# A change to a kernel

A Trainium2 kernel in raw Bass. Each change is traced through the code before it is run; then its result is given, and at the end why.

## The inputs

From the reference program:

~~~python
D_MODEL = 1024
BATCH = 1
SEQ = 512
DEPTH = 2
DEC_BATCH = 1
DEC_SEQ = 32
PAST_LEN = 512
CHUNK = 64
Q_BLOCK = 128
N_EVEN = (DEPTH + 1) // 2
N_ODD = DEPTH // 2
A_WIDTH = D_MODEL // 2
A_QK_DIM = 64
A_V_DIM = 2 * A_QK_DIM
A_HEADS = A_WIDTH // A_V_DIM
B_WIDTH = D_MODEL // 2
B_DK = 128
B_HEADS = B_WIDTH // B_DK
B_DV = B_WIDTH // B_HEADS
C_WIDTH = D_MODEL
C_DK = 128
C_DV = 128
C_HEADS = C_WIDTH // C_DK
CONV_W = 4
D_FF = 2816
EVEN_PROJ = 3 * A_WIDTH + 4 * B_WIDTH
ODD_PROJ = 4 * C_WIDTH + 2 * C_HEADS
NORM_EPS = 1e-6
DIFF_NORM_EPS = 1e-5
kernel_name = 'hybrid_streaming_encoder_step'
~~~

The reference program's inputs, by name, type and shape:

~~~text
x_prompt: float32 [1, 512, 1024]
x_sample: float32 [1, 32, 1024]
cache_attn_k: float32 [1, 1, 512, 4, 2, 64]
cache_attn_v: float32 [1, 1, 512, 4, 128]
state_hgrn: float32 [1, 1, 4, 128, 128]
state_delta: float32 [1, 1, 8, 128, 128]
cache_conv: float32 [1, 1, 3, 3072]
ffn1_norm: float32 [2, 1024]
ffn1_w_in: float32 [2, 1024, 5632]
ffn1_w_out: float32 [2, 2816, 1024]
mix_norm: float32 [2, 1024]
ffn2_norm: float32 [2, 1024]
ffn2_w_in: float32 [2, 1024, 5632]
ffn2_w_out: float32 [2, 2816, 1024]
even_w_in: float32 [1, 1024, 3584]
diff_lambda: float32 [1, 4, 64]
diff_norm: float32 [1, 128]
hgrn_lb_logits: float32 [2, 512]
hgrn_norm: float32 [1, 128]
even_w_out: float32 [1, 1024, 1024]
odd_w_in: float32 [1, 1024, 4112]
conv_w: float32 [1, 4, 3072]
delta_A_log: float32 [1, 8]
delta_dt_bias: float32 [1, 8]
delta_norm: float32 [1, 128]
odd_w_out: float32 [1, 1024, 1024]
final_norm: float32 [1024]
~~~

## The kernel

This version passes the check below. Parts that the changes do not touch are left out, as marked.

~~~python
import math
from contextlib import ExitStack
import numpy as np
import concourse.bass as bass
from concourse import mybir
F32 = mybir.dt.float32
F32R = mybir.dt.float32r
I32 = mybir.dt.int32
ACT = mybir.ActivationFunctionType
ALU = mybir.AluOpType
AX_X = mybir.AxisListType.X
ds = bass.ds
P = 128
D = 1024
KT = D // P
SEQ = 512
DEC = 32
T = SEQ + DEC
TOKENS = (slice(0, 288), slice(288, T))
PCOLS = (slice(224, 512), slice(0, T - 288))
# ... lines 21 to 24 left out
UW = 256
# ... lines 26 to 28 left out
KH = KT // 2
# ... lines 30 to 47 left out
        self.sem = ctx.enter_context(nc.semaphore(name))
        self.credit = credit
    def at(self, count):
        value = count + self.credit
        return max(value, 0) if isinstance(value, int) else value
# ... lines 53 to 56 left out
        self.sem, self.credit = sem, credit
# ... lines 58 to 65 left out
def constants():
# ... lines 67 to 82 left out
    return {
        "c_hmask": hmask.reshape(P, LEVELS * HEADS * 64),
        "c_ident": np.eye(P, dtype=np.float32),
# ... lines 86 to 96 left out
        self.nc, self.at, self.end = nc, start, end
# ... lines 98 to 103 left out
def program(nc, io, stop_after=None):
    with ExitStack() as ctx:
        build(nc, ctx, io)
def build(nc, ctx, io):
# ... lines 108 to 115 left out
    def again(first, count):
        return Later(first.sem, first.credit + count)
    x = sb("x", [P, KT, T])
    raw = [sb(f"raw{s}", [P, KT, UW]) for s in range(2)]
    wh = [sb("wh0", [P, KT, UW], F32R)]
    wl = [sb("wl0", [P, KT, UW], F32R)]
    rstd = sb("rstd", [P, T])
    sq = [sb(f"sq{s}", [P, T]) for s in range(2)]
    ident = sb("ident", [P, P])
    ones = sb("ones", [P, P])
    COLS = 7 * KT + 7 * 24 + 8 + 3
    cols = sb("cols", [P, COLS])
    eps = sb("eps", [P, 2])
    adt = sb("adt", [P, 16])
    lamv = sb("lamv", [P, 8])
    pick = sb("pick", [48, 16], F32R)
    ps = ctx.enter_context(nc.psum_tensor("ps", [P, 8, 512], F32))
    gain = lambda n, m: cols[:, m * 7 + n:m * 7 + n + 1]
    gain_at = lambda n, m: cols[:, ds(m * 7 + n, 1)]
    conv_col = lambda ch, r: cols[:, ds(7 * KT + ch * 7 + r, 1)]
# ... lines 136 to 150 left out
    wh.append(base.buf("wh1", [P, KT, UW], F32R))
    wl.append(base.buf("wl1", [P, KT, UW], F32R))
# ... lines 153 to 156 left out
    xh = base.buf("xh", [P, KT, T], F32R)
    xl = base.buf("xl", [P, KT, T], F32R)
# ... lines 159 to 163 left out
    rows_gain = load.buf("rows_gain", [7, D])
# ... lines 165 to 179 left out
    wsum_first = [w.buf(f"wsum_first{i}", [P, 4, KH, P]) for i, w in enumerate(wsum_at)]
# ... lines 181 to 262 left out
    both = lambda where, name: [where.buf(f"{name}{g}", [P, HEADS, BLK]) for g in range(2)]
# ... lines 264 to 294 left out
    hi_done = sig("hi_done", 2)
    lo_done = sig("lo_done", 2)
    unit_done = sig("unit_done", 2)
    in_loaded = sig("in_loaded")
    in2_loaded = sig("in2_loaded")
    late_loaded = sig("late_loaded")
    vec_loaded = sig("vec_loaded")
    consts_set = sig("consts_set")
    xt_done = sig("xt_done")
    cols_psum = sig("cols_psum")
    cols_ready = sig("cols_ready")
# ... lines 306 to 308 left out
    x_ready = sig("x_ready")
    xh_ready = sig("xh_ready")
    xl_ready = sig("xl_ready")
# ... lines 312 to 316 left out
    gate_psum = sig("gate_psum")
# ... lines 318 to 418 left out
    dl_vt = again(hg_vt, NB + 1)
    dl_kt = again(hg_kt, NB + 1)
# ... lines 421 to 441 left out
    dl_o = again(hg_o, NB + 1)
    dl_oc = again(hg_oc, NB + 1)
    dl_osq = again(hg_osq, NB + 1)
    dl_oss = again(hg_sum, NB + 1)
    dl_ort = again(hg_root, NB + 1)
    dl_orc = again(hg_rec, NB + 1)
    dl_on = again(hg_on, NB + 1)
    dl_ot = again(hg_turn, NB + 1)
    dl_og = again(hg_og, NB + 1)
    dl_hi = again(hg_hi, NB + 1)
    dl_lo = again(hg_lo, NB + 1)
# ... lines 453 to 455 left out
    sm_tables = sig("sm_tables")
    sm_psum = again(cols_psum, 2)
    sm_act = again(xt_done, 8)
    sm_dve = again(cols_ready, 2)
    sm_scaled = again(lam_psum, 1)
# ... lines 461 to 467 stand in the diff
    y_dve = again(an_mul, 4)
    y_stored = again(in2_loaded, 16)
    U_FFN = [0, 19, 20, 41]
    U_EVEN = 1
    U_ODD = 21
# ... lines 473 to 475 left out
        def __init__(self, f, at, kind, pair, s=0, part=0):
# ... lines 477 to 515 left out
    outs_before = [7 * (u.seven // 2) + 3 * u.s for u in sevens] + [7 * (len(sevens) // 2)]
    first_seven = [u[2 * LEAD_PAIRS].seven for u in ffns]
    by_raw = {u.raw: u for units in ffns for u in units}
    plain_of = {raw_index(c): c for c in range(42)}
    def entry(op):
        e = op_entry[op]
# ... lines 522 to 528 stand in the diff
        sp.dma_start(rows_lb[:], io["hgrn_lb_logits"]).then_inc(late_loaded.sem, 16)
        for r, name in enumerate(("diff_norm", "hgrn_norm", "delta_norm")):
            sp.dma_start(rows_g3[r:r + 1, :], io[name]).then_inc(late_loaded.sem, 16)
        sp.dma_start(row_lam[:, 0:256], io["diff_lambda"].rearrange("a r d -> a (r d)")).then_inc(late_loaded.sem, 16)
        sp.dma_start(row_lam[:, 256:264], io["delta_A_log"]).then_inc(late_loaded.sem, 16)
        sp.dma_start(row_lam[:, 264:272], io["delta_dt_bias"]).then_inc(late_loaded.sem, 16)
    def split_hi(act, u, slot, kt=KT):
        act.wait_ge(raw_loaded[slot].sem, raw_loaded[slot].at(8 * (raw_index(u) - slot) + 16))
        act.wait_ge(unit_done.sem, unit_done.at(u - 1))
        if u in whole_after_ring:
            act.wait_ge(op_used.sem, op_used.at(whole_after_ring[u]))
        nc.scalar.activation(wh[slot][:, 0:kt, :], raw[slot][:, 0:kt, :], ACT.Copy).then_inc(hi_done.sem, 1)
    def split_lo(dve, u, slot, kt=KT):
        dve.wait_ge(hi_done.sem, hi_done.at(u + 1))
        nc.vector.tensor_tensor(wl[slot][:, 0:kt, :], raw[slot][:, 0:kt, :], wh[slot][:, 0:kt, :].bitcast(F32),
                                ALU.subtract).then_inc(lo_done.sem, 1)
# ... lines 545 to 547 left out
    def mm3(pe_out, slot, k, c, rh, rl, rk, first, last):
        w_hi = wh[slot][:, k, c * P:(c + 1) * P]
        w_lo = wl[slot][:, k, c * P:(c + 1) * P]
        for a, (w, r) in enumerate(((w_hi, rh), (w_hi, rl), (w_lo, rh))):
            for b in range(2):
                ins = nc.tensor.matmul(ps[:, 2 * pe_out + b, PCOLS[b]], w, r[:, rk, TOKENS[b]],
                                       start=first and a == 0, stop=last and a == 2)
        return ins
    def gain_of(n, m):
# ... lines 557 to 567 stand in the diff
    def feed_dve(dve, n, m):
        dve.wait_ge(xh_ready.sem, xh_ready.at(8 * n + m + 1))
        nc.vector.scalar_tensor_tensor(out=tile(xl, m), in0=tile(x, m), scalar=gain_of(n, m),
                                       in1=tile(xh, m).bitcast(F32), op0=ALU.mult,
                                       op1=ALU.subtract).then_inc(xl_ready.sem, 1)
    def feed_pool(pool, n):
# ... lines 574 to 582 left out
    def stats_pe(pe, n):
        pe.wait_ge(ssq_done.sem, ssq_done.at(8 * (n + 1)))
        for b in range(2):
            ins = nc.tensor.matmul(ps[:, 6 + b, PCOLS[b]], ones[:], ssq[:, TOKENS[b]], start=True, stop=True)
        ins.then_inc(ssq_psum.sem, 1)
    def stats_act(act, n):
        act.wait_ge(ssq_psum.sem, ssq_psum.at(n + 1))
        nc.scalar.activation(two(ssq[:]), halves(3), ACT.Sqrt, scale=1.0 / D, bias=eps[:, 0:1]).then_inc(rms_ready.sem, 1)
# ... lines 591 to 593 left out
    def slot_free(pe, n, slot):
        pe.wait_ge(x_ready.sem, x_ready.at(8 * n + 5 + slot))
# ... lines 596 to 622 left out
    def op_split_hi(act, u, i):
# ... lines 624 to 628 left out
        if op in op_first:
            act.wait_ge(unit_done.sem, unit_done.at(op_first[op]))
# ... lines 631 to 637 left out
        nc.vector.tensor_tensor(lo[:, 0:nk, :], op_source(u, i), hi[:, 0:nk, :].bitcast(F32), ALU.subtract).then_inc(op_lo.sem, 1)
    def block3(pe_out, op, nk, rh, rl, rk, first, last):
        w_hi, w_lo = entry(op)
        for k in range(nk):
            for a, (w, r) in enumerate(((w_hi, rh), (w_hi, rl), (w_lo, rh))):
                for b in range(2):
# ... lines 644 to 664 stand in the diff
            if u.s == 0:
                pe.wait_ge(gate_scaled.sem, gate_scaled.at(2 * LEAD_PAIRS * f + 2 * j + c - 1))
            else:
                if j == 0 and c == 1:
                    pe.wait_ge(rms_ready.sem, rms_ready.at(n + 1))
                    if f == 0:
                        pe.wait_ge(cols_ready.sem, cols_ready.at(2))
                        pe.wait_ge(lam_step.sem, lam_step.at(1))
                if j == 0 and f:
                    slot_free(pe, n, 2 + c)
                pe.wait_ge(h_made.sem, h_made.at(2 * FJ * f + 2 * j + c - 1))
            for h in range(2):
                op = u.op + 2 * c + h
                pe.wait_ge(op_lo.sem, op_lo.at(op + 1))
                block3(2 * u.s + c, op, KH, xh, xl, KH * h, h == 0, h == 1).then_inc(op_used.sem, 1)
    def ffn_seven_pe(pe, u, n):
        f = u.f
        first = u.seven == first_seven[f]
        for i, o in enumerate(S_ORDER):
# ... lines 684 to 687 left out
            if i == 0:
                if first:
# ... lines 690 to 694 left out
            elif i == 1 and not first:
# ... lines 696 to 706 left out
            w_hi, w_lo = entry(op)
            bank = S_BANK[i] + (u.s if S_BANK[i] == 0 else 0)
            for k in range(KH):
                for a, (w, r) in enumerate(((w_hi, 7 + o), (w_hi, o), (w_lo, 7 + o))):
# ... lines 711 to 728 left out
    def ffn_last_pe(pe, u, n):
        f, q = u.f, u.pair
        last_up = ffns[f][u.at - q - 1]
        for i, (c, h) in enumerate(last_blocks(u)):
            op = u.op + i
            pe.wait_ge(op_lo.sem, op_lo.at(op + 1))
            if h == 0:
# ... lines 736 to 742 left out
                else:
                    pe.wait_ge(x_ready.sem, x_ready.at(8 * n + 2 * (q - 2) + c + 1))
# ... lines 745 to 780 left out
    def bop_normed(dve, f, n, k):
        first = 6 if k < KH else 4
        nc.vector.scalar_tensor_tensor(out=bopf[:, first:first + 2, k % KH, :], in0=two(x[:, k, :]), scalar=gain(n, k),
                                       in1=two(rstd[:]), op0=ALU.mult, op1=ALU.mult).then_inc(bop_norm.sem, 1)
    def ffn_lead_act(act, f, n):
# ... lines 786 to 796 left out
        if f == 0:
            act.wait_ge(lam_step.sem, lam_step.at(3))
            nc.scalar.activation(lamv[:, 2:4], lamv[:, 0:2], ACT.Exp).then_inc(lam_exp.sem, 1)
# ... lines 800 to 849 left out
    def ffn_lead_dve(dve, f, n):
        g0, units, c0 = 2 * LEAD_PAIRS * f, ffns[f], U_FFN[f]
        def gate(j, c):
            if j == 0 and c == 0:
                dve.wait_ge(gate_psum.sem, gate_psum.at(f + 1))
            elif j == 0:
                dve.wait_ge(unit_done.sem, unit_done.at(c0 + 1))
# ... lines 857 to 961 left out
    def ffn_last_act(act, u, n, next_unit, final):
# ... lines 963 to 968 left out
        for c in range(2):
            feed_act(act, n, 2 * u.pair + c, c, not final)
# ... lines 971 to 979 left out
    def tail_dve(dve, u):
# ... lines 981 to 984 left out
        elif u.kind == "mid":
            x_update(dve, u, 3)
    def x_update(dve, u, c):
        m = 4 * u.pair + c
        dve.wait_ge(op_used.sem, op_used.at(u.op + c + 1))
        if u.part:
            dve.wait_ge(x_part.sem, x_part.at(part_updates(u, m - 7)))
        nc.vector.scalar_tensor_tensor(out=two(x[:, m, :]), in0=halves(2 + c % 2), scalar=0.5, in1=two(x[:, m, :]),
                                       op0=ALU.mult, op1=ALU.add).then_inc(x_part.sem, 1)
    def ffn_seven_dve(dve, u):
        before, pair, outs, side = ffns[u.f][u.at - 1], u.seven // 2, outs_before[u.seven], u.seven % 2
# ... lines 996 to 1032 left out
            dve.wait_ge(block_out.sem, block_out.at(outs + 4))
            nc.vector.tensor_tensor(sq[0][:], sq[0][:], gbuf[0][:], ALU.mult).then_inc(h_made.sem, 1)
    def ffn_mid_dve(dve, u):
        before, v = ffns[u.f][u.at - 1], ffns[u.f][u.at + 1]
        tail_dve(dve, before)
        weight_sum_dve(dve, v, 0)
# ... lines 1039 to 1048 stand in the diff
        x_update(dve, u, 1)
        op_split_lo(dve, v, 4)
        op_split_lo(dve, v, 5)
        x_update(dve, u, 2)
        op_split_lo(dve, v, 6)
    def ffn_last_dve(dve, u, n, next_unit, final):
        f, q = u.f, u.pair
        before = ffns[f][u.at - 1]
# ... lines 1057 to 1063 left out
        elif next_unit is not None:
            split_lo(dve, next_unit, 0)
        for c in range(2):
# ... lines 1067 to 1069 left out
            nc.vector.scalar_tensor_tensor(out=two(x[:, m, :]), in0=halves(2 * u.s + c), scalar=0.5, in1=two(x[:, m, :]),
                                           op0=ALU.mult, op1=ALU.add).then_inc(x_ready.sem, 1)
        for c in range(2):
            m = 2 * q + c
            if final:
                dve.wait_ge(x_ready.sem, x_ready.at(8 * n + m + 1))
                nc.vector.tensor_scalar(yt[:, m, :], x[:, m, :], gain(6, m), None, ALU.mult).then_inc(y_scaled.sem, 1)
            else:
                feed_dve(dve, n, m)
# ... lines 1079 to 1087 left out
    def out_pe(pe, u0, o, parts, rh, rl, n, src_ready, between=None, jj0=0):
        for jj in range(jj0, 2):
            for q in range(2):
                for i, (k0, k1) in enumerate(parts):
# ... lines 1092 to 1094 left out
                    pe.wait_ge(lo_done.sem, lo_done.at(u + 1))
# ... lines 1096 to 1108 left out
                    for c in range(2):
                        if i == 0:
                            pe.wait_ge(x_ready.sem, x_ready.at(8 * n + 4 * jj + 2 * q + c - 3))
# ... lines 1112 to 1117 left out
                    last.then_inc(unit_done.sem, 1)
    def hgrn_part(pe, slot, rh, rl):
        for b in range(2):
            pe.wait_ge(hg_lo.sem, hg_lo.at(3 if b == 0 else 5))
            for c in range(2):
                for k in range(KT // 2, KT):
                    w_hi, w_lo = wh[slot][:, k, c * P:(c + 1) * P], wl[slot][:, k, c * P:(c + 1) * P]
                    for a, (w, r) in enumerate(((w_hi, rh), (w_hi, rl), (w_lo, rh))):
                        last = nc.tensor.matmul(ps[:, 2 * c + b, PCOLS[b]], w, r[:, k, TOKENS[b]],
                                                start=False, stop=k == KT - 1 and a == 2)
                if b == 1:
                    last.then_inc((res_psum if c == 0 else unit_done).sem, 1)
    def out_act(act, u0, parts, n, end, split_made=False):
        final = end
        def pair(jj, q, end):
# ... lines 1133 to 1136 left out
            for c in range(2):
                feed_act(act, n, 4 * jj + 2 * q + c, c, not final)
# ... lines 1139 to 1141 left out
    def out_dve(dve, u0, o, parts, n, scale, end, split_made=False):
        final = end
        def pair(jj, q, end):
            for i in range(len(parts)):
                step = q * len(parts) + i
                if not (end and q == 1 and i == len(parts) - 1) and not (split_made and jj == 0 and q == 0):
                    split_lo(dve, u0 + 2 * len(parts) * jj + step + 1, (step + 1) % 2, next_kt(parts, i))
            for c in range(2):
# ... lines 1150 to 1152 left out
                else:
                    dve.wait_ge(unit_done.sem, unit_done.at(u0 + len(parts) * (2 * jj + q + 1)))
                nc.vector.scalar_tensor_tensor(out=two(tile(x, m)), in0=halves(2 * q + c), scalar=scale,
                                               in1=two(tile(x, m)), op0=ALU.mult, op1=ALU.add).then_inc(x_ready.sem, 1)
            if final:
                for c in range(2):
                    m = 4 * jj + 2 * q + c
                    dve.wait_ge(x_ready.sem, x_ready.at(8 * n + m + 1))
                    nc.vector.tensor_scalar(yt[:, m, :], x[:, m, :], gain(6, m), None, ALU.mult).then_inc(y_scaled.sem, 1)
            else:
                for c in range(2):
                    feed_dve(dve, n, 4 * jj + 2 * q + c)
# ... lines 1165 to 1167 left out
    def raw_free(sp, index):
        if index < 2:
            return
        if index - 2 in plain_of:
            sp.wait_ge(lo_done.sem, lo_done.at(plain_of[index - 2] + 1))
# ... lines 1173 to 1209 left out
    def even_tile_done(eng, tp):
        if tp % 2 == 0:
            eng.wait_ge(proj_c0.sem, proj_c0.at(tp // 2 + 1))
        else:
            eng.wait_ge(unit_done.sem, unit_done.at(U_EVEN + tp // 2 + 1))
# ... lines 1215 to 1229 left out
    def att_act_steps(act, h):
# ... lines 1231 to 1252 left out
        def first():
# ... lines 1254 to 1256 left out
            nc.scalar.activation(qdec[0:64, 0:DEC], att[0:64, h, SEQ:T], ACT.Copy)
            nc.scalar.activation(qdec[64:P, DEC:2 * DEC], att[64:P, h, SEQ:T], ACT.Copy).then_inc(qd_ready.sem, 1)
# ... lines 1259 to 1267 left out
            for i, dst in enumerate((kd, vd)):
# ... lines 1269 to 1273 left out
        def second():
# ... lines 1275 to 1279 left out
            nc.scalar.activation(att[:, h, 0:SEQ], ps[:, 7, :], ACT.Copy).then_inc(o_copied.sem, 1)
            copy_pt(4)
            act.wait_ge(tr_psum.sem, tr_psum.at(TR * h + TR))
            nc.scalar.activation(att[:, h, SEQ:T], ps[:, 6, 0:DEC], ACT.Copy).then_inc(tr_copied.sem, 1)
            act.wait_ge(tr_copied.sem, tr_copied.at(TR * h + TR))
            act.wait_ge(o_copied.sem, o_copied.at(h + 1))
            nc.scalar.activation(att[:, 4 + h, :], att[:, h, :], ACT.Square).then_inc(an_sq.sem, 1)
        return first, second
    def att_dve_steps(dve, h, evac):
# ... lines 1289 to 1295 left out
        def softmax_in(b):
# ... lines 1297 to 1302 left out
            if b == NB:
                for i, (lo, hi) in enumerate(((0, PAST), (PAST, PAST + DEC))):
# ... lines 1305 to 1319 left out
        def combine(b):
            dve.wait_ge(p_exp.sem, p_exp.at(5 * h + b + 1))
            p, w, c0 = b % 2, width(b), 14 * h + 3 * b
            if b == NB:
                nc.vector.reciprocal(smax[0][0:2 * DEC, 6:7], smax[0][0:2 * DEC, 4:5]).then_inc(comb.sem, 1)
                dve.wait_ge(comb.sem, comb.at(c0 + 1))
                nc.vector.tensor_tensor(smax[0][0:2 * DEC, 7:8], smax[0][0:2 * DEC, 6:7], lamv[0:2 * DEC, 5:6], ALU.mult).then_inc(comb.sem, 1)
# ... lines 1327 to 1331 left out
            nc.vector.tensor_scalar(smax[p][:, 7:8], smax[p][:, 7:8], lamv[:, 4:5], None, ALU.mult).then_inc(comb.sem, 1)
# ... lines 1333 to 1337 left out
        def first(j):
            softmax_in(0)
            vn_copy()
            split_lo(dve, U_EVEN + j + 1, (j + 1) % 2)
# ... lines 1342 to 1349 left out
        def second(j):
            combine(2)
            combine(3)
            split_lo(dve, U_EVEN + j + 1, (j + 1) % 2)
# ... lines 1354 to 1357 left out
        return first, second
    def att_pe_steps(pe, h):
# ... lines 1360 to 1362 left out
        def keys():
            pe.wait_ge(proj_out.sem, proj_out.at(pos(9 if h < 2 else 11) + 1))
            bank6(0)
            for b in range(NB):
                ins = nc.tensor.transpose(ps[:, 6, b * P:(b + 1) * P], ks[:, b * P:(b + 1) * P], ident[:])
            ins.then_inc(tr_psum.sem, 1)
        def vals():
            bank6(1)
            for b in range(NB):
                ins = nc.tensor.transpose(ps[:, 6, b * P:(b + 1) * P], vs[:, b * P:(b + 1) * P], ident[:])
            ins.then_inc(tr_psum.sem, 1)
        def sample_kv():
            bank6(2)
            nc.tensor.transpose(ps[0:DEC, 6, 0:P], ks[:, SEQ:T], ident[:])
            nc.tensor.transpose(ps[0:DEC, 6, P:2 * P], vs[:, SEQ:T], ident[:]).then_inc(tr_psum.sem, 1)
        def past_keys():
            bank6(3)
            pe.wait_ge(pk_loaded.sem, pk_loaded.at(16 * h + 16))
            for b in range(NB):
                ins = nc.tensor.transpose(ps[:, 6, b * P:(b + 1) * P], pks[:, b, :], ident[:])
            ins.then_inc(tr_psum.sem, 1)
        def scores(b):
            pe.wait_ge(biased.sem, biased.at(10 * h + 2 * b))
            if b == NB:
# ... lines 1387 to 1389 left out
                nc.tensor.matmul(ps[0:2 * DEC, 5, 0:DEC], qdec[:], ks[:, SEQ:T], start=True, stop=True).then_inc(sc_psum.sem, 1)
# ... lines 1391 to 1395 left out
        def transpose_p(b):
            pe.wait_ge(p_ready.sem, p_ready.at(5 * h + b + 1))
            bank6(4 + b)
            if b == NB:
                for kb in range(NB):
                    nc.tensor.transpose(ps[:, 6, kb * 2 * DEC:(kb + 1) * 2 * DEC], scd[:, kb * P:(kb + 1) * P], ident[0:64, 0:64])
                nc.tensor.transpose(ps[0:DEC, 6, NB * 2 * DEC:(NB + 1) * 2 * DEC], scd[:, PAST:PAST + DEC],
                                    ident[0:64, 0:64]).then_inc(tr_psum.sem, 1)
                return
            for kb in range(b + 1):
                ins = nc.tensor.transpose(ps[:, 6, kb * P:(kb + 1) * P], sc[b % 2][:, 0, kb * P:(kb + 1) * P], ident[:])
# ... lines 1407 to 1462 left out
    def even_proj_pe(pe, n):
# ... lines 1464 to 1483 left out
        for j in range(14):
            pe.wait_ge(lo_done.sem, lo_done.at(U_EVEN + j + 1))
            for c in range(2):
# ... lines 1487 to 1490 left out
                for q in range(4):
                    for k in (2 * q, 2 * q + 1):
                        if tp == 0:
                            pe.wait_ge(xl_ready.sem, xl_ready.at(8 * n + k + 1))
                        last = mm3(c, j % 2, k, c, xh, xl, k, k == 0, k == KT - 1)
                    if q == 3:
                        last.then_inc((proj_c0 if c == 0 else unit_done).sem, 1)
# ... lines 1498 to 1508 left out
    def even_proj_act(act, n):
# ... lines 1510 to 1514 left out
        for j in range(14):
# ... lines 1516 to 1520 left out
            if j == FIRST + 8:
                act.wait_ge(an_psum.sem, an_psum.at(1))
                nc.scalar.activation(two(an_row), halves(2, 4), ACT.Sqrt, scale=1.0 / P, bias=eps[0:4, 1:2]).then_inc(an_rms.sem, 1)
# ... lines 1524 to 1529 left out
            if j == FIRST + 9:
                for h in range(HEADS):
                    act.wait_ge(an_mul.sem, an_mul.at(h + 1))
                    nc.scalar.activation(mixh[:, h, :], att[:, 8 + h, :], ACT.Copy, scale=lamv[:, 6:7]).then_inc(an_hi.sem, 1)
# ... lines 1534 to 1538 left out
    def even_proj_dve(dve, n):
# ... lines 1540 to 1563 left out
        for h in range(HEADS):
            first, second = att_dve_steps(dve, h, evac)
# ... lines 1566 to 1626 left out
        def bank(self, i, m, rows=None):
# ... lines 1628 to 1636 left out
    def hgrn_pool(pool):
        pool.wait_ge(hg_prep.sem, hg_prep.at(3 + 2 * HEADS))
        pool.wait_ge(att_mixed.sem, att_mixed.at(HEADS))
        pool.wait_ge(unit_done.sem, unit_done.at(U_EVEN + 14))
# ... lines 1641 to 1651 left out
    def hgrn_act(act):
# ... lines 1653 to 1659 left out
        def out(hg):
# ... lines 1661 to 1663 left out
            nc.scalar.activation(hs[hg.a][0:hg.n], hg.rows(), ACT.Square).then_inc(hg_osq.sem, 1)
        def root(hg):
            act.wait_ge(hg_sum.sem, hg_sum.at(hg.turn))
            nc.scalar.activation(hroot[0:hg.n, hg.a, :], hsum[0:hg.n, hg.a, :], ACT.Sqrt, scale=1.0 / P,
                                 bias=eps[0:hg.n, 0:1]).then_inc(hg_root.sem, 1)
# ... lines 1669 to 1689 left out
    def hgrn_dve(dve):
        dve.wait_ge(hg_tables.sem, hg_tables.at(32))
        dve.wait_ge(hg_gate.sem, hg_gate.at(4))
        dve.wait_ge(unit_done.sem, unit_done.at(U_EVEN + 14))
        for hg in hchains:
            nc.vector.tensor_tensor(hq[hg.a][:], hg.tokens(hb, 0), hg.total(0), ALU.mult).then_inc(hg_q0.sem, 1)
        for hg in hchains:
            dve.wait_ge(hg_dg.sem, hg_dg.at(hg.a + 1))
            nc.vector.tensor_tensor(hs[hg.a][0:hg.n, :, 0:hg.n], hg.bank(hg.a, hg.n),
                                    ident[0:hg.n, 0:hg.n].unsqueeze(1).broadcast_to([hg.n, HEADS, hg.n]), ALU.mult).then_inc(hg_s0.sem, 1)
# ... lines 1700 to 1867 left out
    def odd_proj_pe(pe, n):
# ... lines 1869 to 1872 left out
        def tile_part(i, s, c, k0, k1):
            for k in range(k0, k1):
                if i == 0:
                    pe.wait_ge(xl_ready.sem, xl_ready.at(8 * n + k + 1))
# ... lines 1877 to 1909 left out
        for v in range(16):
            s = v % 2
            pe.wait_ge(lo_done.sem, lo_done.at(U_ODD + v + 1))
            for c in range(2):
# ... lines 1914 to 1923 left out
                last.then_inc((proj_c0 if c == 0 else unit_done).sem, 1)
# ... lines 1925 to 2012 left out
    def conv_dve(dve, n):
        def tile_ready(i):
            if i % 2 == 0:
                dve.wait_ge(proj_c0.sem, proj_c0.at(I_ODD // 2 + i // 2 + 1))
            else:
                dve.wait_ge(unit_done.sem, unit_done.at(U_ODD + i // 2 + 1))
        def conv_tile(i):
# ... lines 2020 to 2025 left out
            nc.vector.tensor_tensor(pre[c][:, 6 + SEQ:PADT], flat[:, PAT + SEQ:PAT + T], rstd[:, SEQ:T], ALU.mult).then_inc(proj_out.sem, 1)
# ... lines 2027 to 2080 left out
    def conv_act(act, n):
        def conv_silu(i):
            act.wait_ge(tap.sem, tap.at(3 * i + 3))
            nc.scalar.activation(db[:, i, 0:SEQ], cacc[i % 2][:, 0:SEQ], ACT.Silu)
            nc.scalar.activation(db[:, i, SEQ:T], cacc[i % 2][:, SEQ + 3:SEQ + 3 + DEC], ACT.Silu).then_inc(conv_done.sem, 1)
        def square(i):
            act.wait_ge(conv_done.sem, conv_done.at(i + 1))
            act.wait_ge(l2_psum.sem, l2_psum.at(max(0, i // 2 - 1)))
            nc.scalar.activation(l2q[i % 4][:], db[:, i, :], ACT.Square).then_inc(l2_sq.sem, 1)
        def first_tap(i):
            act.wait_ge(proj_out.sem, proj_out.at(I_ODD + i + 1))
            nc.scalar.activation(cacc[i % 2][:], pre[i % 2][:, 0:PADT - 3], ACT.Copy,
                                 scale=cols[:, 7 * KT + 7 * i:7 * KT + 7 * i + 1]).then_inc(tap0.sem, 1)
# ... lines 2094 to 2096 left out
        def tail_out(r):
# ... lines 2098 to 2100 left out
            act.dma_start(io["conv_prompt"][0, 0, :, D * r:D * r + D], trow[r][0:3, :]).then_inc(tail_stored.sem, 16)
            act.dma_start(io["conv_sample"][0, 0, :, D * r:D * r + D], trow[r][3:6, :]).then_inc(tail_stored.sem, 16)
        for v in range(16):
# ... lines 2104 to 2120 left out
            if v == 10:
                act.wait_ge(l2_psum.sem, l2_psum.at(8))
                nc.scalar.activation(two(l2r), halves(3, 16), ACT.Sqrt, scale=1.0, bias=eps[0:16, 0:1]).then_inc(l2_rt.sem, 1)
# ... lines 2124 to 2163 left out
    def bank(g, i, n, rows=P):
        return ps[0:rows, 4 * g + i, 0:HEADS * n].rearrange("p (h t) -> p h t", h=HEADS)
    ODD_GAIN = cols[:, G3 + 2:G3 + 3]
    def onorm_root(act, dp):
        act.wait_ge(dl_oss.sem, dl_oss.at(dp.e(1)))
        nc.scalar.activation(ort[0:dp.n, dp.b, :], oss[0:dp.n, dp.b, :], ACT.Sqrt, scale=1.0 / P,
                             bias=eps[0:dp.n, 0:1]).then_inc(dl_ort.sem, 1)
# ... lines 2171 to 2304 left out
    def sample_act(act, step):
# ... lines 2306 to 2331 left out
        if step == "o":
            after_psum(act, "o")
            nc.scalar.activation(sO[:], sbank(1, 0), ACT.Copy).then_inc(sm_act.sem, 1)
            nc.scalar.activation(sSq[:], sbank(1, 0), ACT.Square).then_inc(sm_act.sem, 1)
# ... lines 2336 to 2338 left out
        if step == "root":
            after_act(act, "ssc")
            nc.scalar.activation(sSq[:], sSq[:], ACT.Sqrt, scale=1.0 / P, bias=eps[:, 0:1]).then_inc(sm_act.sem, 1)
        if step == "hi":
            after_dve(act, "og")
            nc.scalar.activation(mixh[:, :, SEQ:T], by_head(sO), ACT.Copy, scale=ODD_GAIN).then_inc(sm_act.sem, 1)
# ... lines 2345 to 2354 left out
    def sample_dve(dve, step):
# ... lines 2356 to 2411 left out
        if step == "on":
# ... lines 2413 to 2417 left out
            nc.vector.tensor_tensor(by_head(sO), by_head(sO), dgate[:, :, SEQ:T], ALU.mult).then_inc(sm_dve.sem, 1)
# ... lines 2419 to 2422 left out
    def sample_keys(pool):
        pool.wait_ge(unit_done.sem, unit_done.at(U_ODD + 16))
# ... lines 2425 to 2431 left out
    def delta_act(act, dl, dp):
# ... lines 2433 to 2459 left out
        for l in range(1, dl.levels):
# ... lines 2461 to 2471 left out
            if dp and l == back:
                nc.scalar.activation(touch[:, 0:1], eps[:, 0:1], ACT.Exp)
# ... lines 2474 to 2481 left out
        for g in GROUPS:
            act.wait_ge(dl_oc.sem, dl_oc.at(dl.e(g)))
            act.wait_ge(dl_ks.sem, dl_ks.at(dl.e(g)))
            nc.scalar.activation(dl.rows(1, g), dl.rows(2, g), ACT.Square).then_inc(dl_osq.sem, 1)
    def delta_pool(pool, dl):
# ... lines 2487 to 2499 left out
        eye = ident[0:n, 0:n].unsqueeze(1).broadcast_to([n, HEADS, n])
# ... lines 2501 to 2516 left out
    def delta_dve(dve, dl, dp):
# ... lines 2518 to 2523 left out
        eye = ident[0:n, 0:n].unsqueeze(1).broadcast_to([n, HEADS, n])
# ... lines 2525 to 2592 left out
    def delta_pe(pe, dl, dp):
# ... lines 2594 to 2607 left out
        for g in GROUPS:
            pe.wait_ge(dl_r.sem, dl_r.at(dl.before(g)))
            for h in range(HEADS):
                ins = nc.tensor.transpose(bank(g, 3, P, n)[:, h, :], dl.tokens(2, g)[:, h, :], ident[:])
            ins.then_inc(dl_vt.sem, 1)
        for g in GROUPS:
            pe.wait_ge(dl_vn.sem, dl_vn.at(dl.e(g)))
            for h in range(HEADS):
                ins = nc.tensor.transpose(bank(g, 3, P, n)[:, h, :], dl.tokens(1, g)[:, h, :], ident[:])
            ins.then_inc(dl_kt.sem, 1)
        for g in GROUPS:
            pe.wait_ge(dl_b0.sem, dl_b0.at(dl.e(g)))
            for h in range(HEADS):
                ins = nc.tensor.transpose(bank(g, 0, n, n)[:, h, :], dBl[1][g][0:n, h, 0:n], ident[0:n, 0:n])
            ins.then_inc(dl_z.sem, 1)
        def transpose_x(l, g):
# ... lines 2624 to 2626 left out
            for h in range(HEADS):
                ins = nc.tensor.transpose(bank(g, 2, n, n)[:, h, :], dX[g][0:n, h, 0:n], ident[0:n, 0:n])
# ... lines 2629 to 2698 left out
    def odd_act(act, n):
        gates_act(act)
        conv_act(act, n)
        act.wait_ge(tail_stored.sem, tail_stored.at(96))
        act.wait_ge(l2_done.sem, l2_done.at(16))
        act.wait_ge(unit_done.sem, unit_done.at(U_ODD + 16))
# ... lines 2705 to 2718 left out
        last = DBlock(NB - 1)
# ... lines 2720 to 2731 left out
        last = DBlock(NB - 1)
# ... lines 2733 to 2739 left out
    def odd_pool(pool):
# ... lines 2741 to 2759 left out
        nc.gpsimd.tensor_copy(wh[1][:], raw[1][:]).then_inc(hi_done.sem, 1)
        pool.wait_ge(hi_done.sem, hi_done.at(u + 1))
        nc.gpsimd.tensor_tensor(wl[1][:], raw[1][:], wh[1][:].bitcast(F32), ALU.subtract).then_inc(lo_done.sem, 1)
# ... lines 2763 to 2769 left out
    def odd_out_first(pe):
        last, u0, n = DBlock(NB - 1), U_ODD + 16, 5
        def tile_half(q, c, b):
            for k in range(KT):
                w_hi, w_lo = wh[q][:, k, c * P:(c + 1) * P], wl[q][:, k, c * P:(c + 1) * P]
                for a, (w, r) in enumerate(((w_hi, mixh), (w_hi, dlo), (w_lo, mixh))):
                    ins = nc.tensor.matmul(ps[:, 2 * (2 * q + c) + b, PCOLS[b]], w, r[:, k, TOKENS[b]],
# ... lines 2777 to 2779 left out
        for q in range(2):
            pe.wait_ge(lo_done.sem, lo_done.at(u0 + q + 1))
            pe.wait_ge(dl_v.sem, dl_v.at(last.e(q)))
            pe.wait_ge(dl_s.sem, dl_s.at(last.e(q)))
            for c in range(2):
                pe.wait_ge(x_ready.sem, x_ready.at(8 * n + 2 * q + c - 3))
# ... lines 2786 to 2790 left out
        for q in range(2):
            pe.wait_ge(dl_oc.sem, dl_oc.at(last.e(q)))
            pe.wait_ge(dl_og.sem, dl_og.at(last.e(q)))
            pe.wait_ge(dl_lo.sem, dl_lo.at(2 * NB))
            after_dve(pe, "lo")
            for c in range(2):
# ... lines 2797 to 2815 stand in the diff
                                ident[0:DEC, 0:DEC]).then_inc(xt_done.sem, 1)
    def late_pe(pe):
        pe.wait_ge(late_loaded.sem, late_loaded.at(16 * LATE))
        pe.wait_ge(consts_set.sem, consts_set.at(1))
        pe.wait_ge(rms_ready.sem, rms_ready.at(1))
        pe.wait_ge(cols_ready.sem, cols_ready.at(1))
        for m in range(24):
            nc.tensor.transpose(ps[:, 6, 7 * (KT + m):7 * (KT + m) + 7], rows_conv[:, m * P:(m + 1) * P], ident[0:7, 0:7])
        for m in range(4):
            nc.tensor.transpose(ps[:, 6, LB + 2 * m:LB + 2 * m + 2], rows_lb[:, m * P:(m + 1) * P], ident[0:2, 0:2])
# ... lines 2826 to 2847 stand in the diff
        dve.wait_ge(lam_psum.sem, lam_psum.at(1))
        nc.vector.tensor_copy(adt[:], ps[:, 7, 256:272])
        nc.vector.tensor_copy(lam_all[:], ps[:, 7, 0:256]).then_inc(lam_step.sem, 1)
        dve.wait_ge(lam_step.sem, lam_step.at(1))
        lam_v = lam_all[:].rearrange("p (a b c) -> p a b c", a=2, b=2)
        nc.vector.tensor_tensor(lam_prod[:], lam_v[:, :, 0, :], lam_v[:, :, 1, :], ALU.mult).then_inc(lam_step.sem, 1)
        dve.wait_ge(lam_step.sem, lam_step.at(2))
        nc.vector.reduce_sum(lamv[:, 0:2], lam_prod[:], AX_X).then_inc(lam_step.sem, 1)
    def lam_dve(dve):
        dve.wait_ge(lam_exp.sem, lam_exp.at(1))
        dve.wait_ge(cols_ready.sem, cols_ready.at(2))
        nc.vector.tensor_scalar(lamv[:, 4:5], lamv[:, 3:4], lamv[:, 2:3], -LAM_INIT, ALU.subtract, ALU.add).then_inc(lam_step.sem, 1)
        dve.wait_ge(lam_step.sem, lam_step.at(4))
        nc.vector.memset(lamv[0:DEC, 5:6], 1.0)
        nc.vector.tensor_copy(lamv[DEC:2 * DEC, 5:6], lamv[DEC:2 * DEC, 4:5]).then_inc(lam_step.sem, 1)
        nc.vector.tensor_scalar(lamv[:, 6:7], cols[:, G3:G3 + 1], 1.0 - LAM_INIT, None, ALU.mult).then_inc(lam_step.sem, 1)
# ... lines 2864 to 2866 left out
    def output_pe(pe, n):
        def rows(b, r):
            for m in range(KT):
                ins = nc.tensor.transpose(ps[0:r, 2 * (b % 3) + m // 4, (m % 4) * P:(m % 4 + 1) * P],
                                          yt[:, m, b * P:b * P + r], ident[:])
# ... lines 2872 to 2892 left out
    def output_act(act, n):
        act.wait_ge(ssq_psum.sem, ssq_psum.at(n + 1))
        nc.scalar.activation(ycol[:, 0:NB], ps[:, 6, 0:NB], ACT.Sqrt, scale=1.0 / D, bias=eps[:, 0:1])
        nc.scalar.activation(ycol[0:DEC, NB:NB + 1], ps[0:DEC, 6, NB:NB + 1], ACT.Sqrt, scale=1.0 / D,
                             bias=eps[0:DEC, 0:1]).then_inc(rms_ready.sem, 1)
        act.wait_ge(rstd_ready.sem, rstd_ready.at(n + 1))
        for i, (b, r) in enumerate(YB[0::2]):
# ... lines 2900 to 2908 left out
    def output_sp(sp):
        for i, (b, r) in enumerate(YB[1::2]):
# ... lines 2911 to 2914 left out
    def _(sp):
        xp = io["x_prompt"][0].rearrange("(b p) d -> p b d", p=P)
        sp.dma_start(xnat_dec[:], io["x_sample"][0]).then_inc(in_loaded.sem, 16)
        sp.dma_start(xnat[:, :, 0:D // 2], xp[:, :, 0:D // 2]).then_inc(in_loaded.sem, 16)
# ... lines 2919 to 2923 left out
        for j, unit in enumerate(EVEN_ORDER):
# ... lines 2925 to 2927 left out
        stream_ffn(sp, 2, io["ffn1_w_in"][1], io["ffn1_w_out"][1])
        stream_plain(sp, U_ODD, io["odd_w_in"][0], 8)
        stream_plain(sp, U_ODD + 16, io["odd_w_out"][0], 2)
        stream_ffn(sp, 3, io["ffn2_w_in"][1], io["ffn2_w_out"][1])
        output_sp(sp)
    @block.scalar
# ... lines 2934 to 2949 stand in the diff
        out_act(act, U_EVEN + 14, PLAIN_PARTS, 2, False)
        ffn_act(act, 1, 2, U_FFN[2])
        ffn_act(act, 2, 3, U_ODD)
        odd_act(act, 4)
        out_act(act, U_ODD + 16, PLAIN_PARTS, 5, False, True)
        ffn_act(act, 3, 5)
# ... lines 2956 to 2973 left out
    def _(dve):
        for s in (lo_done, gate_scaled, h_made, proj_out):
            s.credit_by(dve)
        nc.vector.memset(eps[:, 0:1], NORM_EPS)
        nc.vector.memset(eps[:, 1:2], DIFF_EPS)
        nc.vector.memset(ones[:], 1.0).then_inc(consts_set.sem, 1)
# ... lines 2980 to 2991 left out
    def _(pe):
        for s in (unit_done,):
# ... lines 2994 to 3006 left out
OUTPUTS = (
    ("y_prompt", (1, SEQ, D)), ("y_sample", (1, DEC, D)),
    ("k_prompt", (1, 1, SEQ, HEADS, 2, 64)), ("v_prompt", (1, 1, SEQ, HEADS, P)),
# ... lines 3010 to 3018 left out
    io = {name: nc.dram_tensor(name, a.shape, mybir.dt.from_np(a.dtype), kind="ExternalInput").ap()
          for name, a in arrays.items()}
# ... lines 3021 to 3024 left out
~~~

## The check

Each version is built for the chip and then run in the instruction-level simulator with its race detector on. The run must end, and the outputs must be finite and agree with the reference within bounds. A version can fail by a data race, a semaphore race, a deadlock, NaN or inf, wrong values, a read of memory that it has not written, or a refusal by the build. The simulator fills memory that was never written with NaN and refuses most reads of bytes that still belong to an earlier tile. The race detector takes semaphore waits and drains, with what follows from them, as order. Queue order serves between TensorE's matmuls and transposes, except in the row-tile case below; on another engine it does not order a compute instruction's write after an earlier compute instruction's read, whatever the distance. It also counts as data races, when nothing orders them, two engines on one PSUM bank and 32-partition quadrant, reads included; two matmuls from different row tiles of one tiling mode into one bank and quadrant; and two Pool instructions in which different Q7 cores both read or both write the same 16 partitions, the cores being counted from each operand's start partition. A wait on an engine's compute instruction covers its earlier compute instructions. Most reads of SBUF or PSUM bytes last written under another tensor's name are refused, padding included.

## Change 1, to the kernel above

~~~diff
--- before.py
+++ after.py
@@ -461,7 +461,7 @@
     sm_packed = again(lam_exp, 1)
     tail_psum = again(an_wide, 4)
     tail_copied = again(an_hi, 4)
-    tail_stored = again(in_loaded, 32)
+    tail_stored = again(in_loaded, 48)
     y_scaled = again(an_inv, 3)
     y_psum = again(an_psum, 1)
     y_act = again(an_rms, 1)
@@ -522,7 +522,7 @@
         flat = lambda w: w[e // 4][:].rearrange("p k n -> p (k n)")[:, (e % 4) * KH * P:(e % 4 + 1) * KH * P]
         block = lambda w: flat(w).rearrange("p (k n) -> p k n", n=P)
         return block(wh), block(wl)
-    VECS, LATE = 8, 9
+    VECS, LATE = 4, 9
     def late_vectors(sp):
         sp.dma_start(rows_conv[0:4, :], io["conv_w"][0]).then_inc(late_loaded.sem, 16)
         sp.dma_start(rows_conv[4:7, :], io["cache_conv"][0, 0]).then_inc(late_loaded.sem, 16)
@@ -557,11 +557,13 @@
         return gain(n, m) if isinstance(m, int) else gain_at(n, m)
     def tile(buf, m):
         return buf[:, m, :] if isinstance(m, int) else buf[:, ds(m, 1), :].rearrange("p a t -> p (a t)")
-    def feed_act(act, n, m, par, products=True):
+    def feed_act(act, n, m, par, products=True, squares=True):
         act.wait_ge(x_ready.sem, x_ready.at(8 * n + m + 1))
         set_apart(act)
         if products:
             nc.scalar.activation(tile(xh, m), tile(x, m), ACT.Copy, scale=gain_of(n, m)).then_inc(xh_ready.sem, 1)
+        if not squares:
+            return
         act.wait_ge(ssq_done.sem, ssq_done.at(8 * n + m - 1))
         set_apart(act)
         nc.scalar.activation(sq[par][:], tile(x, m), ACT.Square).then_inc(sq_ready.sem, 1)
@@ -644,21 +646,47 @@
                     ins = nc.tensor.matmul(ps[:, 2 * pe_out + b, PCOLS[b]], w[:, k, :], r[:, rk + k, TOKENS[b]],
                                            start=first and k == 0 and a == 0, stop=last and k == nk - 1 and a == 2)
         return ins
+    def first_whole_pe(pe):
+        w_hi, w_lo = wh[0], wl[0]
+        def product(c, k, w, r, first, last):
+            for b in range(2):
+                ins = nc.tensor.matmul(ps[:, 2 * c + b, PCOLS[b]], w[:, k, c * P:(c + 1) * P], r[:, k, TOKENS[b]],
+                                       start=first, stop=last)
+            return ins
+        pe.wait_ge(hi_done.sem, hi_done.at(1))
+        for k in range(KT):
+            pe.wait_ge(xh_ready.sem, xh_ready.at(k + 1))
+            for c in range(2):
+                if k == 0 and c == 1:
+                    pe.wait_ge(x_ready.sem, x_ready.at(6))
+                product(c, k, w_hi, xh, k == 0, False)
+        for k in range(KT):
+            pe.wait_ge(xl_ready.sem, xl_ready.at(k + 1))
+            for c in range(2):
+                product(c, k, w_hi, xl, False, False)
+        pe.wait_ge(lo_done.sem, lo_done.at(1))
+        for c in range(2):
+            for k in range(KT):
+                last = product(c, k, w_lo, xh, False, k == KT - 1)
+            last.then_inc((gate_psum if c == 0 else unit_done).sem, 1)
+            if c == 0:
+                stats_pe(pe, 0)
+        late_pe(pe)
     def ffn_whole_pe(pe, u, n):
+        if u.f == 0:
+            first_whole_pe(pe)
+            return
         c0 = U_FFN[u.f]
         pe.wait_ge(lo_done.sem, lo_done.at(c0 + 1))
         for c in range(2):
-            if u.f:
-                slot_free(pe, n, c)
+            slot_free(pe, n, c)
             for k in range(KT):
                 if c == 0:
                     pe.wait_ge(xl_ready.sem, xl_ready.at(8 * n + k + 1))
                 last = mm3(c, 0, k, c, xh, xl, k, k == 0, k == KT - 1)
             last.then_inc((gate_psum if c == 0 else unit_done).sem, 1)
-            if c == (1 if u.f == 0 else 0):
+            if c == 0:
                 stats_pe(pe, n)
-                if u.f == 0:
-                    late_pe(pe)
     def ffn_plain_pe(pe, u, n):
         f, j = u.f, u.pair
         for c in range(2):
@@ -1039,10 +1067,10 @@
         op_split_lo(dve, v, 0)
         weight_sum_dve(dve, v, 1)
         op_split_lo(dve, v, 1)
+        x_update(dve, u, 0)
         weight_sum_dve(dve, v, 2)
         weight_sum_dve(dve, v, 3)
         hidden_lo(dve, before, 0, 1)
-        x_update(dve, u, 0)
         op_split_lo(dve, v, 2)
         hidden_lo(dve, before, 1, 2)
         op_split_lo(dve, v, 3)
@@ -2797,19 +2825,17 @@
                 ins = tile_half(q, c, 1)
                 ins.then_inc((res_psum if c == 0 else unit_done).sem, 1)
     def load_pe(pe):
-        pe.wait_ge(vec_loaded.sem, vec_loaded.at(16 * VECS))
+        pe.wait_ge(in_loaded.sem, in_loaded.at(48))
         for m in range(KT):
-            ins = nc.tensor.transpose(ps[:, 6, 7 * m:7 * m + 7], rows_gain[:, m * P:(m + 1) * P], ident[0:7, 0:7])
-        ins.then_inc(cols_psum.sem, 1)
-        for m in range(KT):
-            if m == 0:
-                pe.wait_ge(in_loaded.sem, in_loaded.at(32))
             if m == 2:
-                pe.wait_ge(cols_ready.sem, cols_ready.at(1))
+                pe.wait_ge(vec_loaded.sem, vec_loaded.at(16 * VECS))
+                for g in range(KT):
+                    ins = nc.tensor.transpose(ps[:, 0, 7 * g:7 * g + 7], rows_gain[:, g * P:(g + 1) * P], ident[0:7, 0:7])
+                ins.then_inc(cols_psum.sem, 1)
             if m == KT // 2:
                 pe.wait_ge(in2_loaded.sem, in2_loaded.at(16))
             pe.wait_ge(x_ready.sem, x_ready.at(m - 2))
-            s = 1 + m % 3
+            s = 1 + (m + 1) % 3
             for b in range(NB):
                 nc.tensor.transpose(ps[:, 2 * s, b * P:(b + 1) * P], xnat[:, b, m * P:(m + 1) * P], ident[:])
             nc.tensor.transpose(ps[:, 2 * s + 1, 0:DEC], xnat_dec[:, m * P:(m + 1) * P],
@@ -2826,22 +2852,24 @@
         nc.tensor.transpose(ps[:, 6, G3:G3 + 3], rows_g3[:], ident[0:3, 0:3]).then_inc(cols_psum.sem, 1)
         nc.tensor.matmul(ps[:, 7, 0:272], ones[0:1, :], row_lam[:], start=True, stop=True).then_inc(lam_psum.sem, 1)
     def load_dve(dve):
+        def turned(m):
+            dve.wait_ge(xt_done.sem, xt_done.at(m + 1))
+            s = 1 + (m + 1) % 3
+            nc.vector.tensor_copy(x[:, m, 0:SEQ], ps[:, 2 * s, :])
+            nc.vector.tensor_copy(x[:, m, SEQ:T], ps[:, 2 * s + 1, 0:DEC]).then_inc(x_ready.sem, 1)
+        turned(0)
+        turned(1)
         dve.wait_ge(cols_psum.sem, cols_psum.at(1))
-        nc.vector.tensor_copy(cols[:, 0:7 * KT], ps[:, 6, 0:7 * KT]).then_inc(cols_ready.sem, 1)
+        nc.vector.tensor_copy(cols[:, 0:7 * KT], ps[:, 0, 0:7 * KT]).then_inc(cols_ready.sem, 1)
         nc.vector.tensor_copy(pick[0:32, :], ident[0:32, 0:16])
         nc.vector.tensor_copy(pick[32:48, :], ident[32:48, 32:48])
-        for m in range(KT):
-            dve.wait_ge(xt_done.sem, xt_done.at(m + 1))
-            s = 1 + m % 3
-            nc.vector.tensor_copy(x[:, m, 0:SEQ], ps[:, 2 * s, :])
-            nc.vector.tensor_copy(x[:, m, SEQ:T], ps[:, 2 * s + 1, 0:DEC]).then_inc(x_ready.sem, 1)
-            if m == KT // 2:
-                split_lo(dve, 0, 0)
-            if m:
-                if m == 1:
-                    dve.wait_ge(cols_ready.sem, cols_ready.at(1))
-                feed_dve(dve, 0, m - 1)
+        dve.wait_ge(cols_ready.sem, cols_ready.at(1))
+        for m in range(2, KT):
+            turned(m)
+            feed_dve(dve, 0, m - 2)
+        feed_dve(dve, 0, KT - 2)
         feed_dve(dve, 0, KT - 1)
+        split_lo(dve, 0, 0)
     def late_dve(dve):
         dve.wait_ge(cols_psum.sem, cols_psum.at(2))
         nc.vector.tensor_copy(cols[:, 7 * KT:COLS], ps[:, 6, 7 * KT:COLS]).then_inc(cols_ready.sem, 1)
@@ -2934,16 +2962,19 @@
     def _(act):
         for s in (hi_done, tap0):
             s.credit_by(act)
-        act.dma_start(ident[:], io["c_ident"]).then_inc(vec_loaded.sem, 16)
-        for l in range(2):
-            for r, name in enumerate(("ffn1_norm", "mix_norm", "ffn2_norm")):
-                act.dma_start(rows_gain[3 * l + r:3 * l + r + 1, :], io[name][l:l + 1, :]).then_inc(vec_loaded.sem, 16)
+        act.dma_start(ident[:], io["c_ident"]).then_inc(in_loaded.sem, 16)
+        for r, name in enumerate(("ffn1_norm", "mix_norm", "ffn2_norm")):
+            act.dma_start(rows_gain[r:r + 4:3, :], io[name]).then_inc(vec_loaded.sem, 16)
         act.dma_start(rows_gain[6:7, :], io["final_norm"].rearrange("(a n) -> a n", a=1)).then_inc(vec_loaded.sem, 16)
+        act.wait_ge(consts_set.sem, consts_set.at(1))
+        nc.scalar.activation(lamv[:, 7:8], eps[:, 0:1], ACT.Square)
         act.wait_ge(cols_ready.sem, cols_ready.at(1))
         for m in range(KT):
-            if m == KT // 2:
+            if m == 3:
                 split_hi(act, 0, 0)
-            feed_act(act, 0, m, m % 2)
+            feed_act(act, 0, m, m % 2, squares=m < 2)
+        for m in range(2, KT):
+            feed_act(act, 0, m, m % 2, products=False)
         ffn_act(act, 0, 0, U_EVEN)
         even_proj_act(act, 1)
         hgrn_act(act)
~~~

### Trace

1. Hunks in order.
- `tail_stored` base on `in_loaded` goes 32 to 48.
- `VECS` goes 8 to 4 (`vec_loaded`).
- `feed_act` gains `squares`, with an early return before the `sq`/`sq_ready` part.
- `first_whole_pe` replaces the f = 0 case of `ffn_whole_pe`: banks 0 to 3, then `stats_pe` (banks 6, 7) between c = 0 and c = 1, then `late_pe`.
- `ffn_mid_dve`: `x_update(dve, u, 0)` moves above two weight sums and `hidden_lo(dve, before, 0, 1)`.
- `load_pe`: waits `in_loaded` 48; gain transposes go to bank 0 at m = 2; slot is `1 + (m + 1) % 3`.
- `load_dve`: `turned`, gain copy from bank 0, feeds two behind, `split_lo` last.
- Act: `ident` counts on `in_loaded`, three strided gain DMAs, a Square into `lamv[:, 7:8]`, `split_hi` at m = 3, squares 2..7 in a second loop.

2. DMA counts. `in_loaded` receives 16 from `ident` on Act, 16 from `xnat_dec` and 16 from the first `xnat` half: 48. The PE waits for the whole sum, so it does not matter which DMA lands first. The Trainium skill's DMA page warns that a partial count can be met by another DMA's increments; 48 is the full count. `tail_stored.at(96)` becomes 144, and the tail stores come long after the 48 wait. `vec_loaded`: three DMAs for r = 0..2 plus `final_norm`, 4 × 16 = 64 = `16 * VECS`. Any reuse of `vec_loaded` in the omitted signal lines cannot be seen.

3. Do the strided rows match? `rows_gain[r:r + 4:3, :]` gives rows 0,3; 1,4; 2,5. The sources have two rows (`[l:l+1, :]` with l in 0..1 before). Row 3l + r receives layer l, as before, and row 6 is `final_norm`. The partition step sits in dim 0, and this is a DMA, so the compute-engine rule of one row per step does not apply. All seven rows are written before the transposes read them.

4. Slots in `load_pe`. m = 0: s = 2, banks 4,5. m = 1: s = 3, banks 6,7. m = 2: s = 1, banks 2,3. m = 3 returns to banks 4,5 and waits `x_ready.at(1)`, the copy of m = 0. m = 5 uses banks 2,3 after `x_ready` 3 (m = 2). m = 7 uses banks 6,7 after `x_ready` 5 (m = 4). `turned` has the same formula. Bank 0 belongs to no slot, and the DVE reads it only after `cols_psum` 1. `pick` reads `ident` after that wait too, and the PE had waited for `ident`.

5. Can the load phase lock? DVE needs `xt_done` 1, 2, then `cols_psum` 1; the PE reaches these with `x_ready` thresholds of 0 or less. `cols_ready` 1 releases Act. DVE trip m = 2: `turned(2)`, then `feed_dve(0, 0)` needs `xh_ready` 1, which needs only `x_ready` 1. Trip m = 5: `x_ready` 6, then the feed needs `xh_ready` 4, which needs `x_ready` 4 and Act's `split_hi` at m = 3, whose raw load is index 0 (`raw_free` returns at once). Trip m = 7: `turned(7)`, feed 5 needs `xh_ready` 6. Feeds 6 and 7 need 7 and 8, both after `x_ready` 8. `split_lo` then needs `hi_done.at(1)`, given at Act's m = 3. The PE's m = 7 needs only `x_ready` 5. No cycle.

6. Squares. The order remains 0..7. m = 2 waits `ssq_done.at(1)`, so Pool has consumed `sq[0]` of m = 0; m = 7 waits 6, consuming m = 5 of the same parity. `sq_ready` still rises once per m. The second loop skips products, so `xh_ready` totals 8. `set_apart` is omitted from the print, but is called at the same two places.

7. `first_whole_pe` banks. Does the first matmul into bank 0 meet the DVE read of gains? It waits `xh_ready` 1; Act's product came after `cols_ready.at(1)`, set by that DVE copy. Ordered. c = 1 opens banks 2,3 after `x_ready.at(6)`, exactly m = 5, the last slot user there. Later matmuls follow in TensorE queue order. `start` is true only at k = 0 of the first sweep, for each bank once; `last` is at `w_lo`, k = 7. Three products for each k and c: hi·xh, hi·xl, lo·xh. Correct, with the sum order alone changed.

8. Operand readiness. `wh[0]` has `hi_done.at(1)`, each `xh`/`xl` tile has its own count, and `wl[0]` has `lo_done.at(1)`. `split_lo` writes `wl[0]` while the PE may read `wh[0]`: different buffer, both sides reading `wh[0]`.

9. `stats_pe` placed before c = 1 finishes: it waits `ssq_done.at(8)`, fed by Act's second loop and Pool, neither awaiting this PE unit. Banks 6,7: square 7 follows `x_ready` 8, so the DVE copy of m = 7 has ended. Banks 2,3 keep their open group, since `start` clears only its own bank. `ones` comes before the DVE increments already awaited. Then `unit_done` and `late_pe`, which waits `rms_ready.at(1)` before writing banks 6,7. Act's root depends on `ssq_psum`, already sent, and later units use the same order (c = 0, stats, c = 1), so the order suits Act.

10. Late columns: `late_dve` copies `7 * KT:COLS` from bank 6 only; columns 0:56 live in bank 0 and were already copied. Moving them loses nothing. Plain unit s = 1, c = 0 into banks 4,5 is after `ssq_done` 8, hence after m = 6's copy.

11. The Act Square: `eps[:, 0:1]` is written before the `ones` memset, and a wait on that instruction's `consts_set` covers it. `lamv[:, 7:8]` is touched by no printed line; the others use columns 0:7. The input is 1e-6, finite.

12. `x_update(dve, u, 0)` waits `op_used.at(u.op + 1)`. Does the PE's operation 0 of the mid unit need `hidden_lo(dve, before, 0, 1)` or weight sums 2, 3, now behind it? Those sums belong to `v`, the next unit. The old order had this wait before `hidden_lo(dve, before, 1, 2)`, so the operation cannot depend on hidden tile 1 of `before`; a contraction over that pair would take both tiles, which speaks against tile 0 too. The mid PE lines and Act's order around `op_split_hi` are left out, so a cycle through Act's wait for sum 2 cannot be excluded.

13. Data effects of that move: it reads banks 4,5 after their matmul and updates x tile `4 * u.pair`, with its earlier partial update awaited through `x_part`. The order among x updates remains 0, 1, 2, 3, so `x_part` counts keep their meaning. PE operations waiting on the freed bank are released sooner.

14. Weighing. The riskiest new PSUM access is the bank 2 opening by c = 1, closed by `pe.wait_ge(x_ready.sem, x_ready.at(6))`; bank 0 is closed by `xh_ready` behind `cols_ready`. The remaining doubt is a deadlock at the moved `x_update`, on unprinted lines, with evidence from the old order against it. A pass is forecast.

Verdict before the run: it passes the check (chance of passing: 77 in 100).

### Result

The version passed the check. It also gave the right result on a Trainium2 chip.

## Why change 1 passed

A near version failed with a data race:

~~~text
PsumBankConflict: PSUM bank conflict (core 0): DVE READ(ps) and the earlier PE WRITE(ps) both use PSUM bank 2, partitions 0-31, and nothing orders them: the earlier instruction is PE instruction #59 and engine DVE is only synchronized with PE instructions through #43.
Prior Instruction I-11848 :  PE Matmult out=[dt.float32@ps_set+1248:[[4096, 128], [1, 288]]] in=[dt.float32r@xh_53_set+1088:[[4352, 128], [1, 288]], dt.float32r@wh0_set+640:[[2048, 128], [1, 128]]] start_tensor_calc=False stop_tensor_calc=False tile_size=(128, 128) tile_position=(0, 0) 
[cut]
~~~

From that version to this one:

~~~diff
--- before.py
+++ after.py
@@ -658,4 +658,6 @@
             pe.wait_ge(xh_ready.sem, xh_ready.at(k + 1))
             for c in range(2):
+                if k == 0 and c == 1:
+                    pe.wait_ge(x_ready.sem, x_ready.at(6))
                 product(c, k, w_hi, xh, k == 0, False)
         for k in range(KT):
@@ -2834,5 +2836,5 @@
                 pe.wait_ge(in2_loaded.sem, in2_loaded.at(16))
             pe.wait_ge(x_ready.sem, x_ready.at(m - 2))
-            s = 1 + m % 3
+            s = 1 + (m + 1) % 3
             for b in range(NB):
                 nc.tensor.transpose(ps[:, 2 * s, b * P:(b + 1) * P], xnat[:, b, m * P:(m + 1) * P], ident[:])
@@ -2853,5 +2855,5 @@
         def turned(m):
             dve.wait_ge(xt_done.sem, xt_done.at(m + 1))
-            s = 1 + m % 3
+            s = 1 + (m + 1) % 3
             nc.vector.tensor_copy(x[:, m, 0:SEQ], ps[:, 2 * s, :])
             nc.vector.tensor_copy(x[:, m, SEQ:T], ps[:, 2 * s + 1, 0:DEC]).then_inc(x_ready.sem, 1)
~~~

The tightest place is the first matmul with c = 1. It opens banks 2 and 3 while `load_dve` may still be copying transposes out of slot banks. With `s = 1 + (m + 1) % 3`, banks 2 and 3 serve m = 2 and m = 5, so `pe.wait_ge(x_ready.sem, x_ready.at(6))` covers the copy of m = 5, their last reader. Banks 4 and 5 then end with m = 6, and banks 6 and 7 with m = 7. The printed writes there come later, behind the squares of all eight tiles. Bank 0 is safe because `xh_ready` follows Act's wait on `cols_ready`, which the DVE read of the gains raises.

The near version used `s = 1 + m % 3`, which gives banks 2 and 3 to m = 0, 3 and 6, and it had no such wait. Its message names a PE write at `ps_set+1248`, which is bank 2, column 224. The operands `xh_53_set+1088` and `wh0_set+640` give k = 2, c = 1. In its trip of the loop that write waits only for `xh_ready` 3. The DVE read is likely the copy of m = 6. Waiting for count 6 under the old rotation would not have covered it. The deciding rule is in the PSUM page and the check: two engines on one bank and quadrant must be ordered, reads included.

The trace in hindsight. The forecast was right. Step 7 decided it: it tied c = 1 to `x_ready.at(6)` and m = 5, using the rotation recounted in step 4. Steps 5, 6 and 9 correctly closed the load cycle, the `sq` reuse and banks 6 and 7. Step 12 rested on left-out mid-unit PE and Act lines; the run settles its doubt about a deadlock at the moved `x_update`. Any unseen reuse of `vec_loaded` (step 2) caused no failure either, and the left-out `set_apart` in step 6 did no harm.

To carry over. When matmuls start while a rotating PSUM load phase is still being copied out, find the last index that uses each bank under the exact slot formula, and check that the wait before the first matmul there covers that copy.
